# A change to a kernel

A Trainium2 kernel in Tile for eight cores. Each change is traced through the code before it is run; then its result is given, and at the end why.

## The inputs

From the reference program:

~~~python
D_MODEL = 1024
BATCH = 1
SEQ = 256
DEPTH = 2
D_MIX = D_MODEL
GLA_HEADS = 4
GLA_DV = D_MIX // 2 // GLA_HEADS
GLA_DK = GLA_DV // 2
GLA_RANK = 16
GLA_GATE_NORM = 16.0
HG_HEADS = 4
HG_DK = 128
HG_DV = D_MIX // 2 // HG_HEADS
CHUNK = 64
D_FF_DENSE = 2816
N_EXPERTS = 8
TOP_K = 2
D_FF_EXPERT = 3584
PLE_DIM = 256
EPS = 1e-6
HEAD_EPS = 1e-5
F_MIN = 1e-6
GLA_QK = GLA_HEADS * GLA_DK
GLA_V = GLA_HEADS * GLA_DV
HG_K = HG_HEADS * HG_DK
HG_V = HG_HEADS * HG_DV
IN_SPLIT_SIZES = (GLA_QK, GLA_QK, GLA_V, GLA_V, GLA_RANK, GLA_RANK,
                  HG_K, HG_K, HG_K, HG_V, HG_V)
D_IN_PROJ = sum(IN_SPLIT_SIZES)
kernel_name = "hybrid_gla_hgrn2_moe_bidir_encoder"
_drawn_inputs = setup_float32
def setup_float32(seed: int = 0) -> dict:
    key = jax.random.key(0)
    ks = jax.random.split(key, 24)
    f32 = jnp.float32
    def nrm(k, shape, fan_in):
        return jax.random.normal(k, shape, f32) * (fan_in ** -0.5)
    def gain(k, shape):
        return 1.0 + 0.05 * jax.random.normal(k, shape, f32)
    n_dense = (DEPTH + 1) // 2
    n_moe = DEPTH // 2
    return {
        "x": jax.random.normal(ks[0], (BATCH, SEQ, D_MODEL), f32),
        "p": jax.random.normal(ks[1], (DEPTH, BATCH, SEQ, PLE_DIM), f32),
        "w_in": nrm(ks[2], (DEPTH, D_MODEL, D_IN_PROJ), D_MODEL),
        "gla_wg2": nrm(ks[3], (DEPTH, 2, GLA_RANK, GLA_QK), GLA_RANK),
        "gla_bg": 0.1 * jax.random.normal(ks[4], (DEPTH, 2, GLA_QK), f32),
        "hg_lb_logits": jax.random.normal(ks[5], (DEPTH, 2, HG_K), f32),
        "gla_onorm": gain(ks[6], (DEPTH, GLA_DV)),
        "hg_onorm": gain(ks[7], (DEPTH, HG_DV)),
        "w_out": nrm(ks[8], (DEPTH, D_MIX, D_MODEL), D_MIX),
        "norm_mix": gain(ks[9], (DEPTH, D_MODEL)),
        "norm_ffn": gain(ks[10], (DEPTH, D_MODEL)),
        "w_dense_gate": nrm(ks[11], (n_dense, D_MODEL, D_FF_DENSE), D_MODEL),
        "w_dense_up": nrm(ks[12], (n_dense, D_MODEL, D_FF_DENSE), D_MODEL),
        "w_dense_down": nrm(ks[13], (n_dense, D_FF_DENSE, D_MODEL), D_FF_DENSE),
        "w_router": nrm(ks[14], (n_moe, D_MODEL, N_EXPERTS), D_MODEL),
        "w_exp_gate": nrm(ks[15], (n_moe, N_EXPERTS, D_MODEL, D_FF_EXPERT), D_MODEL),
        "w_exp_up": nrm(ks[16], (n_moe, N_EXPERTS, D_MODEL, D_FF_EXPERT), D_MODEL),
        "w_exp_down": nrm(ks[17], (n_moe, N_EXPERTS, D_FF_EXPERT, D_MODEL), D_FF_EXPERT),
        "w_ple_proj": nrm(ks[18], (DEPTH, PLE_DIM, D_MODEL), PLE_DIM),
        "w_ple_gate": nrm(ks[19], (DEPTH, D_MODEL, D_MODEL), D_MODEL),
        "norm_ple": gain(ks[20], (DEPTH, D_MODEL)),
        "norm_final": gain(ks[21], (D_MODEL,)),
    }
def setup_float32(seed=0):
    import zlib
    import numpy as np
    out = dict(_drawn_inputs(seed))
    spreads = {}
    factors = {}
    for name, (base, spread) in spreads.items():
        noise = np.random.default_rng([zlib.crc32(name.encode()), seed]).standard_normal(out[name].shape)
        drawn = base * np.exp(spread * noise) if base else spread * noise
        out[name] = __import__('jax').numpy.asarray(drawn.astype(out[name].dtype))
    for name, factor in factors.items():
        out[name] = (out[name] * factor).astype(out[name].dtype)
    return out
def setup_inputs():
    return {k: jnp.asarray(v).astype(jnp.bfloat16) for k, v in setup_float32(0).items()}
~~~

## The kernel

This version passes the check below. Parts that the changes do not touch are left out, as marked.

~~~python
import numpy as np
import concourse.bass as bass
from concourse import mybir
BF = mybir.dt.bfloat16
F32 = mybir.dt.float32
AF = mybir.ActivationFunctionType
ALU = mybir.AluOpType
EX = ("core_a", "core_b", "hbm")
GROUPS = [list(range(8))]
D = 1024
HALVES = (64, 32, 16, 8, 4)
def input_shard_spec():
# ... lines 13 to 42 left out
        on = np.ones((128, 128), np.float32)
# ... lines 44 to 46 left out
        out.append(np.concatenate(cols, axis=1))
    return np.stack(out)
def kernel(tc, ins, outs):
# ... lines 50 to 53 left out
    NPL = 16
# ... lines 55 to 69 left out
    ):
# ... lines 71 to 79 left out
        def issue(budget=1e9, after=None):
            while jobs and budget > 0.4:
                o, a = jobs.pop(0)
                budget -= cost(o)
                d = nc.sync.dma_start(out=o, in_=a)
                if after is not None:
                    tc.add_manual_dep(
                        d.ins, after.ins.name, mybir.DependencyInfo(mybir.DependencyClass.Sync, mybir.DependencyReason.DATA), reason="loads beside the exchange"
                    )
                    after = None
        sdma = nc.scalar.dma_start
        def yone():
# ... lines 92 to 100 stand in the diff
        nc.sync.dma_start(out=xt[:, 0, :], in_=ins["x"][0, 0:128, :])
        sdma(out=xt[:, 1, :], in_=ins["x"][0, 128:256, :])
        def load_win(l):
            w = wp.tile([128, 8, 784], BF, name="win", tag="win")
            src = ins["w_in"][l].rearrange("(k p) c -> p k c", p=128)
# ... lines 106 to 122 left out
        def load_square(name, l, tag):
            w = wp.tile([128, 8, 1024], BF, name=tag, tag=tag)
            src = ins[name][l].rearrange("(k p) c -> p k c", p=128)
# ... lines 126 to 132 left out
        idn = keep.tile([128, 128], BF, name="idn")
        sdma(out=idn[:], in_=eye[:, :])
        rows = keep.tile([128, 128], BF, name="rows")
        wide = keep.tile([128, 512], BF, name="wide")
# ... lines 137 to 149 left out
        dc = keep.tile([128, NPL, 128], BF, name="dc")
# ... lines 151 to 162 left out
        wr = keep.tile([128, 8, 8], BF, name="wr")
# ... lines 164 to 168 left out
        wout0 = load_square("w_out", 0, "wout")
        wdg = wp.tile([128, 8, 352], BF, name="wdg")
        dma(out=wdg[:], in_=ins["w_dense_gate"][0].rearrange("(k p) f -> p k f", p=128))
        wdu = wp.tile([128, 8, 352], BF, name="wdu")
        dma(out=wdu[:], in_=ins["w_dense_up"][0].rearrange("(k p) f -> p k f", p=128))
        wdd = wp.tile([128, 3, 1024], BF, name="wdd")
        dma(out=wdd[:, 0:2, :], in_=ins["w_dense_down"][0, 0:256, :].rearrange("(k p) c -> p k c", p=128))
        dma(out=wdd[0:96, 2, :], in_=ins["w_dense_down"][0, 256:352, :])
# ... lines 177 to 182 stand in the diff
        nc.vector.memset(onesv[:], 1.0 / 128)
        epsD = keep.tile([128, 1], F32, name="epsD")
        nc.vector.memset(epsD[:], 1e-6)
        epsH = keep.tile([128, 1], F32, name="epsH")
        nc.vector.memset(epsH[:], 1e-5)
        vecs = keep.tile([128, 128], F32, name="vecs")
        mixw = keep.tile([128, 16], F32, name="mixw")
        def warm(n):
# ... lines 191 to 196 stand in the diff
        nfin = vecs[:, 48:56]
        def rstd_of(ps, eps, dst, scale=1.0):
            nc.scalar.activation(dst, ps, AF.Ln, bias=eps, scale=scale)
            nc.scalar.activation(dst, dst, AF.Exp, scale=-0.5)
# ... lines 201 to 207 stand in the diff
        nc.vector.tensor_tensor_reduce(junk2[:], xt[:, 1, :], xt[:, 1, :], 1.0, 0.0, ALU.mult, ALU.add, ss[:, 1:2])
        rs = wk.tile([128, 2], F32, name="rs")
        rstd_of(ss[:], epsD[:], rs[:], scale=1.0 / 1024)
        nc.vector.tensor_copy(mixw[:], pt[:, 0:16])
        xs = wk2.tile([128, 2, 1024], BF, name="xs", tag="sm1")
        for j in range(2):
            nc.vector.tensor_scalar(xs[:, j, :], xt[:, j, :], rs[:, j : j + 1], None, ALU.mult)
        uT = wk.tile([128, 8, 256], BF, name="uT", tag="t4b")
# ... lines 216 to 223 left out
        hres = keep.tile([128, 8, 32], F32, name="hres")
        hf = hres[:].rearrange("p k t -> p (k t)")
# ... lines 226 to 239 left out
        def lower_bounds():
# ... lines 241 to 257 left out
            nc.vector.tensor_tensor(lbt[:, 3, :], lbt[:, 1, :], lbt[:, 2, :], ALU.mult)
        def local_norm(wvec, dst):
            sq = wk2.tile([128, 8, 32], BF, name="sq")
            nc.vector.tensor_tensor(sq[:], hres[:], hres[:], ALU.mult)
            p = one()
            for k in range(8):
                nc.tensor.matmul(p[:, 0:32], onesd[:], sq[:, k, :], start=k == 0, stop=k == 7)
            rr = wk2.tile([128, 32], F32, name="rr")
# ... lines 266 to 276 stand in the diff
            ph = one()
            for j in range(2):
                for k in range(8):
                    mm(ph[:, 128 * j : 128 * j + 128], u(k, j), win[:, k, 144:272], start=k == 0, stop=k == 7)
# ... lines 281 to 283 left out
            pga = one()
# ... lines 285 to 287 left out
            pk = one()
            for c, w0, sw in ((0, 16, 0), (128, 16, 1), (256, 80, 0)):
                for k in range(8):
                    for j in range(2):
                        mm(pk[64 * j : 64 * j + 64, c : c + 128], win[:, k, w0 : w0 + 64], u(k, 1 - j if sw else j), start=k == 0, stop=k == 7, tile_position=(0, 64 * j))
            gm = wk2.tile([128, 3, 128], F32, name="gm")
            nc.scalar.activation(gm[:, 1, :], ga, AF.Abs)
            nc.vector.tensor_scalar(gm[:, 0, :], ga, -460.0, 0.0, ALU.max, ALU.min)
            nc.scalar.activation(gm[:, 1, :], gm[:, 1, :], AF.Exp, scale=-1.0)
            nc.scalar.activation(gm[:, 2, :], gm[:, 1, :], AF.Ln, bias=1.0)
            gg = wk2.tile([128, 2, 64], BF, name="gg")
            nc.vector.tensor_tensor(gg[:].rearrange("p a b -> p (a b)"), gm[:, 0, :], gm[:, 2, :], ALU.subtract)
            zz = [wk.tile([128, 1024], F32, name=n, tag=n) for n in ("z", "e", "sg")]
# ... lines 301 to 307 stand in the diff
            if l == 0:
# ... lines 309 to 323 stand in the diff
                else:
                    mm(pes[0][:, 0:128], lw, dc[:, 1, :], start=True, stop=True, **pos)
                    mm(pes[0][:, 128:256], lw, dc[:, 0, :], start=True, stop=True, **pos)
                    mm(pes[0][:, 256:512], lw, dc[:, 3:5, :], start=True, stop=True, **pos)
                mm(pes[1], lw, dc[:, 5:9, :], start=True, stop=True, **pos)
# ... lines 329 to 341 stand in the diff
            b7 = [128, 7, 128]
# ... lines 343 to 372 stand in the diff
                sl = slice(128 * j, 128 * j + 128)
                nc.vector.tensor_tensor(qt2[:, j], ehg[j][:, 1:8, :], hq[:, sl].unsqueeze(1).to_broadcast(b7), ALU.mult)
                nc.vector.tensor_tensor(kt2[:, j], ehg[j][:, 0:7, :], hk[:, sl].unsqueeze(1).to_broadcast(b7), ALU.mult)
            pl = [(2, 1), (3, 2), (4, 3), (5, 4), (6, 5), (0, 6)]
            def scores(kx_, kk, qq, sm, j):
                p1 = one()
                p2 = one()
                mm(p2[:, 0:128], kx_, qq(0), start=True, stop=True)
                for i in range(2):
                    mm(p2[:, 128 + 128 * i : 256 + 128 * i], kk(pl[4 + i][0]), qq(pl[4 + i][1]), start=True, stop=True)
                for i in range(4):
                    mm(p1[:, 128 * i : 128 * i + 128], kk(pl[i][0]), qq(pl[i][1]), start=True, stop=True)
                raw = wk2.tile([128, 2, 128], BF, name="raw", bufs=2)
                nc.scalar.copy(raw[:].rearrange("p a b -> p (a b)"), p2[:, 128:384])
                nc.gpsimd.tensor_tensor(sm[:, j, 5:7, :], raw[:], dc[:, 13:15, :], ALU.mult)
                nc.scalar.activation(sm[:, j, 4, :], p2[:, 0:128], AF.Copy, scale=fwdcol if j else bwdcol)
                nc.vector.tensor_tensor(sm[:, j, 0:4, :], p1[:].rearrange("p (a b) -> p a b", b=128), dc[:, 9:13, :], ALU.mult)
                return p2
# ... lines 391 to 405 stand in the diff
            pv = one()
            for j in range(2):
                for k in range(8):
# ... lines 409 to 475 stand in the diff
            nc.vector.tensor_tensor(
                gz[:].rearrange("p (m t) -> p m t", t=32), pg[:, 0:256].rearrange("p (m t) -> p m t", t=32), rr[:].unsqueeze(1).to_broadcast([128, 8, 32]), ALU.mult
            )
            nc.scalar.activation(gz[:], gz[:], AF.Tanh, scale=0.5)
# ... lines 480 to 527 stand in the diff
            def load_unit(fp, tag=None):
                if tag == "dense":
                    t = [wp.tile([128, 2048], BF, name="u" + x, tag=x)[:] for x in ("wdg", "wdu", "wdd")]
                elif tag:
# ... lines 532 to 537 left out
                ed_ = t[2].rearrange("p (k c) -> p k c", c=1024)
                for t_, w_ in ((eg_, wge), (eu_, wue)):
                    for h in range(2):
                        dma(out=t_[:, 4 * h : 4 * h + 4, :], in_=w_[:, 4 * h : 4 * h + 4, 256 * fp : 256 * fp + 256])
# ... lines 542 to 547 stand in the diff
                    issue(7.9, sent)
                    own_tokens()
                else:
                    units.append(load_unit(5, "win"))
                    issue(7.4, sent)
            ple0 = []
# ... lines 554 to 556 left out
            vi = local_norm(nffn(0), v[:])
            win1 = load_win(1)
            def beside_v0():
# ... lines 560 to 606 stand in the diff
            units.append(load_unit(6, "wout"))
            for fp in range(7, 13):
# ... lines 609 to 637 stand in the diff
            for j in range(2):
                nc.vector.max(mx[:, j, :], lg[:, j, :])
            b28 = [128, 2, 8]
            nc.vector.tensor_tensor(ex[:, 0], lg[:], mx[:, :, 0:1].to_broadcast(b28), ALU.subtract)
# ... lines 642 to 648 stand in the diff
            nc.vector.tensor_tensor(ex[:, 1], ex[:, 1], sel[:].unsqueeze(1).to_broadcast(b28), ALU.mult)
            mown = sc[:, 2, :]
            nc.vector.reduce_sum(mown, ex[:, 1], axis=mybir.AxisListType.X)
            mbf = wk.tile([128, 2], BF, name="mbf")
            nc.vector.tensor_copy(mbf[:], mown)
            ppos = one()
# ... lines 655 to 659 left out
            pos = wk.tile([128, 4], F32, name="pos")
            nc.vector.tensor_copy(pos[:, 0:3], ppos[:, 0:3])
            cnt = wk.tile([128, 1], mybir.dt.int32, name="cnt")
            nc.vector.tensor_copy(cnt[:], pos[:, 2:3])
            gow = sc[:, 3, :]
            nc.vector.tensor_tensor(ex[:, 0], ex[:, 0], ex[:, 1], ALU.mult)
            nc.vector.reduce_sum(gow, ex[:, 0], axis=mybir.AxisListType.X)
# ... lines 667 to 673 stand in the diff
                sgt = wk.tile([128, 2, n], BF, name="sgt", tag="sgt")
                for j in range(2):
                    nc.vector.tensor_scalar(st[:, j, :], iot[:, i0 : i0 + n], pos[:, j : j + 1], mown[:, j : j + 1], ALU.is_equal, ALU.mult)
                vg = wk.tile([128, 8, n], BF, name="vg", tag="t2a")
                pvs = [one(), one()]
                for k in range(8):
                    for j in range(2):
                        mm(pvs[k // 4][:, 128 * (k % 4) : 128 * (k % 4) + n], vtok[:, j, 128 * k : 128 * k + 128], st[:, j, :], start=j == 0, stop=j == 1)
# ... lines 682 to 685 left out
                pg = one()
# ... lines 687 to 714 left out
                ys = wk.tile([128, 1024], BF, name="ys", tag="t4b")
                nc.scalar.copy(ys[0:n, 0:512], yp[0][0:n, :])
                nc.vector.tensor_copy(ys[0:n, 512:1024], yp[1][0:n, :])
                for mp in range(4):
                    pd = one()
# ... lines 720 to 733 stand in the diff
                u = load_unit(fp)
                issue()
                jobs.extend(kept)
# ... lines 737 to 739 left out
            prs = [ple_proj(1, ple1[1])]
            with tc.If(many > CAP):
                expert_pass(CAP, 128, reload)
# ... lines 743 to 758 stand in the diff
~~~

## The check

Each version is built for the chip and then run in the instruction-level simulator with its race detector on. The run must end, and the outputs must be finite and agree with the reference within bounds. A version can fail by a data race, a semaphore race, a deadlock, NaN or inf, wrong values, a read of memory that it has not written, or a refusal by the build. The simulator fills memory that was never written with NaN and refuses most reads of bytes that still belong to an earlier tile. Tile gives a tile its slot at its first write; tiles of one tag take their slots in the order in which the code first writes them, while other ready work may be reordered; a deadlock over slots is found when the kernel is built.

## Change 1, to the kernel above

~~~diff
--- before.py
+++ after.py
@@ -92,9 +92,10 @@
             return pp.tile([128, 512], F32, name="y", tag="y", bufs=2)
         def one():
             return pp.tile([128, 512], F32, name="b", tag="b", bufs=6)
-        recv_o = [keep.tile([128, 8, 3, 32], BF, name=f"recv_o{l}") for l in range(2)]
-        recv_v = [keep.tile([128, 8, 8, 32], BF, name="recv_v")] * 2
-        recv_p = [keep.tile([128, 8, 8, 32], BF, name="recv_p")] * 2
+        recv_a = [keep.tile([128, 8, 2, 32], BF, name=f"recv_a{l}") for l in range(2)]
+        recv_b = [keep.tile([128, 8, 32], BF, name=f"recv_b{l}") for l in range(2)]
+        recv_v = keep.tile([128, 8, 8, 32], BF, name="recv_v")
+        recv_p = [keep.tile([128, 8, 4, 32], BF, name=f"recv_p{h}") for h in range(2)]
         recv_u = keep.tile([128, 8, 8, 32], BF, name="recv_u")
         recv_f = recv_u[:].rearrange("p k r t -> p k (r t)")
         xt = wk2.tile([128, 2, 1024], BF, name="xt", tag="sm0")
@@ -177,6 +178,8 @@
         issue()
         ones = keep.tile([128, 128], BF, name="ones")
         nc.vector.memset(ones[:], 1.0)
+        zer = keep.tile([1, 128], BF, name="zer")
+        nc.vector.memset(zer[:], 0.0)
         onesd = keep.tile([128, 128], BF, name="onesd")
         nc.vector.memset(onesd[:], 1.0 / 1024)
         onesv = keep.tile([128, 128], BF, name="onesv")
@@ -191,6 +194,9 @@
             p = one()
             for i in range(n):
                 nc.tensor.matmul(p[:], onesd[:], wide[:], start=True, stop=True)
+        def opened(p, n, parts=128):
+            nc.tensor.matmul(p[0:parts, 0:n], zer[:, 0:parts], wide[0:1, 0:n], start=True, stop=False)
+            return p
         nmix = lambda l, k: mixw[:, 8 * l + k : 8 * l + k + 1]
         nffn = lambda l: vecs[:, 16 + 8 * l : 24 + 8 * l]
         nple = lambda l: vecs[:, 32 + 8 * l : 40 + 8 * l]
@@ -201,7 +207,7 @@
         ss = wk.tile([128, 2], F32, name="ss")
         junk = wk.tile([128, 1024], BF, name="junk", tag="t2a")
         junk2 = wk2.tile([128, 1024], BF, name="junk2", tag="sm1")
-        warm(13)
+        warm(9)
         pt = one()
         nc.tensor.matmul(pt[:, 0:16], rows[0:16, :], idn[0:16, 0:16], start=True, stop=True)
         nc.scalar.activation(junk[:], xt[:, 0, :], AF.Square, accum_out=ss[:, 0:1])
@@ -266,11 +272,14 @@
             rstd_of(p[:, 0:32], epsD[:], rr[:])
             hw = wk2.tile([128, 8, 32], F32, name="hw")
             nc.gpsimd.tensor_tensor(hw[:], hres[:], wvec.unsqueeze(2).to_broadcast([128, 8, 32]), ALU.mult)
-            return nc.vector.tensor_tensor(dst, hw[:], rr[:].unsqueeze(1).to_broadcast([128, 8, 32]), ALU.mult)
+            for h in range(2):
+                i = nc.vector.tensor_tensor(dst[:, 4 * h : 4 * h + 4], hw[:, 4 * h : 4 * h + 4], rr[:].unsqueeze(1).to_broadcast([128, 4, 32]), ALU.mult)
+            return i
         def mixer(l, u, win, g2, wout):
             mm = nc.tensor.matmul
             as3 = lambda a: a.rearrange("p (s t) -> p s t", t=32)
-            send = wk2.tile([128, 8, 3, 32], BF, name="send")
+            send_a = wk2.tile([128, 8, 2, 32], BF, name="send_a")
+            send_b = wk2.tile([128, 8, 32], BF, name="send_b")
             pa = one()
             for k in range(8):
                 mm(pa[0:16, 0:256], win[:, k, 0:16], u(k), start=k == 0, stop=k == 7)
@@ -301,7 +310,7 @@
             z, e, sg = zz
             gh = wk2.tile([128, 2, 128], BF, name="gh")
             ghf = gh[:].rearrange("p a b -> p (a b)")
-            t4 = slice(768, 1024)
+            t1, t2, t4 = slice(512, 768), slice(0, 512), slice(768, 1024)
             nc.vector.tensor_scalar(z[:, t4], ph[:, 0:256], -44.0, None, ALU.max)
             nc.scalar.activation(e[:, t4], z[:, t4], AF.Exp, scale=-1.0)
             nc.scalar.activation(sg[:, t4], e[:, t4], AF.Ln, bias=1.0)
@@ -309,15 +318,12 @@
                 nc.vector.tensor_scalar(ghf, sg[:, t4], -1.0, float(np.log(1e-6)), ALU.mult, ALU.max)
             else:
                 nc.scalar.activation(sg[:, t4], sg[:, t4], AF.Exp, scale=-1.0)
-            def forget_tail():
                 s3 = sg[:, t4].rearrange("p (a b) -> p a b", a=2)
                 nc.vector.tensor_tensor(s3, s3, lbt[:, 3:4, :].to_broadcast([128, 2, 128]), ALU.mult)
                 nc.vector.tensor_tensor(s3, s3, lbt[:, 2:3, :].to_broadcast([128, 2, 128]), ALU.add)
                 nc.vector.tensor_scalar(sg[:, t4], sg[:, t4], 1e-6, None, ALU.max)
-                nc.scalar.activation(ghf, sg[:, t4], AF.Ln)
             gkq = wk2.tile([128, 3, 128], BF, name="gkq")
-            nc.vector.tensor_copy(gkq[:, 0:2, :].rearrange("p a b -> p (a b)"), pk[:, 0:256])
-            nc.scalar.activation(gkq[:, 2, :], pk[:, 256:384], AF.Copy, scale=0.125)
+            nc.vector.tensor_copy(gkq[:].rearrange("p a b -> p (a b)"), pk[:, 0:384])
             def exps(pes, lw, j, pos):
                 if j == 0:
                     mm(pes[0], lw, dc[:, 1:5, :], start=True, stop=True, **pos)
@@ -329,13 +335,37 @@
             pe = [yone(), yone()]
             for j in range(2):
                 exps([p[64 * j : 64 * j + 64, :] for p in pe], gg[:, j, :], j, dict(tile_position=(0, 64 * j)))
+            px = one()
             for j in range(2):
-                mm(pk[64 * j : 64 * j + 64, 384:512], gg[:, 1 - j, :], dc[:, 0 if j == 0 else 2, :], start=True, stop=True, tile_position=(0, 64 * j))
+                mm(px[64 * j : 64 * j + 64, 0:128], gg[:, 1 - j, :], dc[:, 0 if j == 0 else 2, :], start=True, stop=True, tile_position=(0, 64 * j))
+            ehg = []
+            def hg_exps(j):
+                ps = [yone(), yone()] if j else [one(), one()]
+                exps([p[:] for p in ps], gh[:, j, :], j, {})
+                return ps
+            def hg_decays(ps):
+                eh = wk2.tile([128, 8, 128], BF, name="ee", bufs=3)
+                for i in range(2):
+                    nc.scalar.activation(eh[:, 4 * i : 4 * i + 4, :].rearrange("p a b -> p (a b)"), ps[i][:], AF.Exp)
+                ehg.append(eh)
+            if l == 0:
+                pe0 = hg_exps(0)
+            pf = one()
+            for o, c0 in ((0, 144), (256, 272)):
+                for k in range(8):
+                    mm(pf[:, o : o + 256], win[:, k, c0 : c0 + 128], u(k), start=k == 0, stop=k == 7)
+            pr = one()
+            for k in range(8):
+                mm(pr[:, 0:256], win[:, k, 656:784], u(k), start=k == 0, stop=k == 7)
             ee = wk2.tile([128, 8, 128], BF, name="ee", bufs=3)
             for i in range(2):
                 nc.scalar.activation(ee[:, 4 * i : 4 * i + 4, :].rearrange("p a b -> p (a b)"), pe[i][:], AF.Exp, scale=1.0 / 16)
+            if l:
+                nc.scalar.activation(ghf, sg[:, t4], AF.Ln)
+            else:
+                hg_decays(pe0)
             ex = wk2.tile([128, 128], BF, name="ex")
-            nc.scalar.activation(ex[:], pk[:, 384:512], AF.Exp, scale=1.0 / 16)
+            nc.scalar.activation(ex[:], px[:, 0:128], AF.Exp, scale=1.0 / 16)
             qt = wk2.tile([128, 1, 7, 128], BF, name="qt")
             kt = wk2.tile([128, 1, 7, 128], BF, name="kt")
             kx = wk2.tile([128, 128], BF, name="kx")
@@ -343,30 +373,25 @@
             nc.vector.tensor_tensor(qt[:, 0], ee[:, 1:8, :], gkq[:, 2:3, :].to_broadcast(b7), ALU.mult)
             nc.vector.tensor_tensor(kt[:, 0], ee[:, 0:7, :], gkq[:, 0:1, :].to_broadcast(b7), ALU.mult)
             nc.gpsimd.tensor_tensor(kx[:], ex[:], gkq[:, 1, :], ALU.mult)
-            pf = one()
-            for o, c0 in ((0, 144), (256, 272)):
-                for k in range(8):
-                    mm(pf[:, o : o + 256], win[:, k, c0 : c0 + 128], u(k), start=k == 0, stop=k == 7)
-            if l:
-                forget_tail()
             hq = wk2.tile([128, 256], BF, name="hq")
             hk = wk2.tile([128, 256], BF, name="hk")
-            t2 = slice(0, 512)
             nc.vector.tensor_scalar(z[:, t2], pf[:], -44.0, None, ALU.max)
-            nc.scalar.activation(e[:, t2], z[:, t2], AF.Exp, scale=-1.0)
-            nc.scalar.activation(sg[:, t2], e[:, t2], AF.Ln, bias=1.0)
-            nc.scalar.activation(sg[:, t2], sg[:, t2], AF.Exp, scale=-1.0)
+            nc.vector.tensor_scalar(z[:, t1], pr[:, 0:256], -44.0, None, ALU.max)
+            for t in (t2, t1):
+                nc.scalar.activation(e[:, t], z[:, t], AF.Exp, scale=-1.0)
+            for t in (t2, t1):
+                nc.scalar.activation(sg[:, t], e[:, t], AF.Ln, bias=1.0)
+            for t in (t2, t1):
+                nc.scalar.activation(sg[:, t], sg[:, t], AF.Exp, scale=-1.0)
             omlb = 1.0 if l == 0 else lbc[:, 3:4]
             nc.vector.scalar_tensor_tensor(hk[:], e[:, 0:256], omlb, sg[:, 0:256], ALU.mult, ALU.mult)
             nc.vector.scalar_tensor_tensor(hq[:], z[:, 256:512], 128.0**-0.5, sg[:, 256:512], ALU.mult, ALU.mult)
-            ehg = []
-            for j in range(2):
-                pe = [yone(), yone()] if j else [one(), one()]
-                exps([p[:] for p in pe], gh[:, j, :], j, {})
-                eh = wk2.tile([128, 8, 128], BF, name="ee", bufs=3)
-                for i in range(2):
-                    nc.scalar.activation(eh[:, 4 * i : 4 * i + 4, :].rearrange("p a b -> p (a b)"), pe[i][:], AF.Exp)
-                ehg.append(eh)
+            if l:
+                hg_decays(hg_exps(0))
+            hg_decays(hg_exps(1))
+            if l == 0:
+                head_gains()
+            nc.vector.scalar_tensor_tensor(send_a[:, :, 1, :], as3(z[:, t1]), wrow[l][:], as3(sg[:, t1]), ALU.mult, ALU.mult)
             qt2 = wk2.tile([128, 2, 7, 128], BF, name="qt2")
             kt2 = wk2.tile([128, 2, 7, 128], BF, name="kt2")
             def planes(j):
@@ -391,15 +416,14 @@
             def attend(kind, p2, sm, j):
                 vo = 128 * kind
                 o = p2[:, 384:512]
-                for i in range(7):
+                for i in (0, 1, 2, 3, 4, 5, 6):
                     mm(o, vv[:, 1 - j if i == 4 else j, vo : vo + 128], sm[:, j, i, :], start=i == 0, stop=i == 6)
-                return nc.scalar.copy(send[:, 4 * j : 4 * j + 4, kind, :], as3(o))
+                if kind:
+                    return nc.scalar.copy(send_b[:, 4 * j : 4 * j + 4, :], as3(o))
+                return nc.scalar.activation(send_a[:, 4 * j : 4 * j + 4, 0, :], as3(o), AF.Copy, scale=0.125)
             sm = [wk2.tile([128, 2, 7, 128], BF, name=f"sm{i}", tag=f"sm{i}") for i in range(2)]
             sg0 = lambda j: scores(kx[64 * j : 64 * j + 64, :], lambda i: kt[64 * j : 64 * j + 64, 0, i, :], lambda i: qt[64 * j : 64 * j + 64, 0, i, :], sm[0], j)
             sh0 = lambda j: scores(kt2[:, 1 - j, 1, :], lambda i: kt2[:, j, i, :], lambda i: qt2[:, j, i, :], sm[1], j)
-            t1 = slice(512, 768)
-            if l == 0:
-                head_gains()
             pg = [sg0(0), sg0(1)]
             planes(0)
             planes(1)
@@ -409,67 +433,67 @@
                     mm(pv[:, 256 * j : 256 * j + 256], u(k, j), win[:, k, 400:656], start=k == 0, stop=k == 7)
             vv = wk2.tile([128, 2, 256], BF, name="vv")
             nc.scalar.copy(vv[:].rearrange("p a b -> p (a b)"), pv[:])
-            pr = one()
-            for k in range(8):
-                mm(pr[:, 0:256], win[:, k, 656:784], u(k), start=k == 0, stop=k == 7)
-            nc.vector.tensor_scalar(z[:, t1], pr[:, 0:256], -44.0, None, ALU.max)
-            nc.scalar.activation(e[:, t1], z[:, t1], AF.Exp, scale=-1.0)
-            nc.scalar.activation(sg[:, t1], e[:, t1], AF.Ln, bias=1.0)
-            nc.scalar.activation(sg[:, t1], sg[:, t1], AF.Exp, scale=-1.0)
+            attend(0, pg[0], sm[0], 0)
+            sent = attend(0, pg[1], sm[0], 1)
+            cc.remote_dma_broadcast_einops(
+                recv_a[l][:].rearrange("p r a b -> p r (a b)"), send_a[:].rearrange("p r a b -> p r (a b)"), remote_sem=sem["o%da" % l], rearrange="R p S f -> S p R f"
+            )
             ph0 = sh0(0)
-            attend(0, pg[0], sm[0], 0)
-            attend(0, pg[1], sm[0], 1)
             ph1 = sh0(1)
-            nc.vector.scalar_tensor_tensor(send[:, :, 2, :], as3(z[:, t1]), wrow[l][:], as3(sg[:, t1]), ALU.mult, ALU.mult)
             attend(1, ph0, sm[1], 0)
             sent = attend(1, ph1, sm[1], 1)
-            cc.remote_dma_broadcast_einops(
-                recv_o[l][:].rearrange("p r a b -> p r (a b)"), send[:].rearrange("p r a b -> p r (a b)"), remote_sem=sem["o%d" % l], rearrange="R p S f -> S p R f"
-            )
+            cc.remote_dma_broadcast_einops(recv_b[l][:], send_b[:], remote_sem=sem["o%db" % l], rearrange="R p S f -> S p R f")
             after_send(l, sent)
-            cc.wait_inc(sem["o%d" % l], 16, acquire=[recv_o[l][:]])
-            rv = recv_o[l][:].rearrange("p (h d) k t -> p h d k t", d=2)
-            o = wk2.tile([128, 4, 2, 32], F32, name="osum")
-            arrived["o%d" % l] = nc.vector.tensor_tensor(o[:], rv[:, :, 0, 0:2, :], rv[:, :, 1, 0:2, :], ALU.add)
-            osq = wk2.tile([128, 256], BF, name="osq")
-            of = o[:].rearrange("p a b t -> p (a b t)")
-            nc.vector.tensor_tensor(osq[:], of, of, ALU.mult)
+            cc.wait_inc(sem["o%da" % l], 16, acquire=[recv_a[l][:]])
+            cc.wait_inc(sem["o%db" % l], 16, acquire=[recv_b[l][:]])
+            ra = recv_a[l][:].rearrange("p (h d) k t -> p h d k t", d=2)
+            rb = recv_b[l][:].rearrange("p (h d) t -> p h d t", d=2)
+            b4 = lambda a: a.rearrange("p (h t) -> p h t", t=32)
             pn = one()
-            mm(pn[:, 0:256], onesv[:], osq[:], start=True, stop=True)
-            rr = wk2.tile([128, 256], F32, name="rr2")
-            rstd_of(pn[:, 0:256], epsH[:], rr[:])
+            pm = opened(one(), 256)
+            ys = []
             for kind in range(2):
-                nc.vector.tensor_tensor(o[:, :, kind, :], o[:, :, kind, :], rv[:, :, kind, 2, :], ALU.mult)
-            y = wk2.tile([128, 4, 2, 32], BF, name="y")
-            nc.vector.tensor_tensor(y[:].rearrange("p a b t -> p (a b t)"), of, rr[:], ALU.mult)
-            pm = one()
-            for m in range(8):
-                for c in range(8):
-                    mm(pm[:, 32 * m : 32 * m + 32], wout[:, c, 128 * m : 128 * m + 128], y[:, c % 4, c // 4, :], start=c == 0, stop=c == 7)
+                o = wk2.tile([128, 128], F32, name=f"osum{kind}")
+                osq = wk2.tile([128, 128], BF, name=f"osq{kind}")
+                rr = wk2.tile([128, 128], F32, name=f"rro{kind}")
+                y = wk2.tile([128, 4, 32], BF, name=f"y{kind}")
+                o0, o1 = (rb[:, :, 0, :], rb[:, :, 1, :]) if kind else (ra[:, :, 0, 0, :], ra[:, :, 1, 0, :])
+                nc.vector.tensor_tensor(b4(o[:]), o0, o1, ALU.add)
+                nc.vector.tensor_tensor(osq[:], o[:], o[:], ALU.mult)
+                pnk = pn[:, 128 * kind : 128 * kind + 128]
+                mm(pnk, onesv[:], osq[:], start=True, stop=True)
+                rstd_of(pnk, epsH[:], rr[:])
+                nc.vector.tensor_tensor(b4(o[:]), b4(o[:]), ra[:, :, kind, 1, :], ALU.mult)
+                nc.vector.tensor_tensor(y[:].rearrange("p a t -> p (a t)"), o[:], rr[:], ALU.mult)
+                ys.append(y)
+            for c in range(8):
+                for m in range(8):
+                    mm(pm[:, 32 * m : 32 * m + 32], wout[:, c, 128 * m : 128 * m + 128], ys[c // 4][:, c % 4, :], start=False, stop=c + m == 14)
             nc.vector.tensor_tensor(hf, hf, pm[:, 0:256], ALU.add)
         def ple_proj(l, pj):
             pr = one()
             for m in range(8):
                 for c in range(2):
                     nc.tensor.matmul(pr[:, 32 * m : 32 * m + 32], pj[:, c, 128 * m : 128 * m + 128], pT[:, l, c, :], start=c == 0, stop=c == 1)
-            prs = wk2.tile([128, 256], F32, name="prs", tag="osum")
+            prs = wk2.tile([128, 256], F32, name="prs", tag="gm")
             nc.scalar.activation(prs[:], pr[:, 0:256], AF.Copy, scale=0.5)
             return prs
-        def ple(l, w, prs):
+        def ple(l, w, prs, pg):
             mm = nc.tensor.matmul
             u3 = wk2.tile([128, 8, 32], BF, name="u3")
-            nc.vector.tensor_tensor(u3[:], hres[:], nple(l).unsqueeze(2).to_broadcast([128, 8, 32]), ALU.mult)
             sq = wk2.tile([128, 8, 32], BF, name="sq")
-            nc.scalar.activation(sq[:], hres[:], AF.Square)
+            for h in range(2):
+                H = slice(4 * h, 4 * h + 4)
+                nc.vector.tensor_tensor(u3[:, H], hres[:, H], nple(l)[:, H].unsqueeze(2).to_broadcast([128, 4, 32]), ALU.mult)
+                nc.scalar.activation(sq[:, H], hres[:, H], AF.Square)
             ps = one()
-            pg = one()
             rr = wk2.tile([128, 32], F32, name="rr")
-            for m in range(8):
-                for c in range(8):
-                    mm(pg[:, 32 * m : 32 * m + 32], w[:, c, 128 * m : 128 * m + 128], u3[:, c, :], start=c == 0, stop=c == 7)
-                if m == 2:
+            for c in range(8):
+                if c == 4:
                     for k in range(8):
                         mm(ps[:, 0:32], onesd[:], sq[:, k, :], start=k == 0, stop=k == 7)
+                for m in range(8):
+                    mm(pg[:, 32 * m : 32 * m + 32], w[:, c, 128 * m : 128 * m + 128], u3[:, c, :], start=False, stop=c + m == 14)
             rstd_of(ps[:, 0:32], epsD[:], rr[:])
             nc.scalar.preload_act_table_set("silu_and_others")
             gz = wk2.tile([128, 256], F32, name="gz")
@@ -480,48 +504,55 @@
             nc.scalar.preload_act_table_set("natural_log_exp_and_others")
             nc.vector.scalar_tensor_tensor(gz[:], gz[:], 1.0, prs[:], ALU.add, ALU.mult)
             nc.vector.tensor_tensor(hf, hf, gz[:], ALU.add)
-        arrived = {}
-        def gather(dst, src, name, pat="R p f -> S p R f", between=None):
-            cc.remote_dma_broadcast_einops(dst, src, remote_sem=sem[name], repeat=pat)
+        def gather(dst, src, name, pat="R p k t -> S p k R t", between=None):
+            for h in range(2):
+                H = slice(4 * h, 4 * h + 4)
+                cc.remote_dma_broadcast_einops(dst[:, H], src[:, H], remote_sem=sem[name + "ab"[h]], repeat=pat)
             if between:
                 between()
-            cc.wait_inc(sem[name], 16, acquire=[dst])
+            for h in range(2):
+                cc.wait_inc(sem[name + "ab"[h]], 16, acquire=[dst[:, 4 * h : 4 * h + 4]])
         def glu(dst, pg, n, parts):
             eg = wk2.tile([128, 256], F32, name="eg", bufs=2)
             P = slice(0, parts)
             nc.scalar.activation(eg[P, 0:n], pg[P, 0, :], AF.Silu)
             return nc.vector.tensor_tensor(dst, eg[P, 0:n], pg[P, 1, :], ALU.mult)
-        def fold_partials(l, part, between=None):
-            cc.remote_dma_broadcast_einops(recv_p[l][:].rearrange("p r a b -> p r (a b)"), part, remote_sem=sem["p%d" % l], rearrange="R p S f -> S p R f")
-            if between:
-                between()
-            cc.wait_inc(sem["p%d" % l], 16, acquire=[recv_p[l][:]])
-            p = one()
+        def send_partials(l, part, h):
+            cc.remote_dma_broadcast_einops(
+                recv_p[h][:].rearrange("p r a b -> p r (a b)"), part[h].rearrange("p r a b -> p r (a b)"), remote_sem=sem["p%d%s" % (l, "ab"[h])], rearrange="R p S f -> S p R f"
+            )
+        def fold_partials(l):
             n = 5 if l else 8
-            for r in range(n, 8):
-                nc.vector.tensor_tensor(hf, hf, recv_p[l][:, r].rearrange("p a b -> p (a b)"), ALU.add)
-            for r in range(n):
-                arrived["p%d" % l] = nc.tensor.matmul(p[:, 0:256], idn[:], recv_p[l][:, r].rearrange("p a b -> p (a b)"), start=r == 0, stop=r == n - 1)
-            nc.vector.tensor_tensor(hf, hf, p[:, 0:256], ALU.add)
+            for h in range(2):
+                cc.wait_inc(sem["p%d%s" % (l, "ab"[h])], 16, acquire=[recv_p[h][:]])
+            for h in range(2):
+                p = one()
+                hh = hf[:, 128 * h : 128 * h + 128]
+                rp = lambda r: recv_p[h][:, r].rearrange("p a b -> p (a b)")
+                for r in range(n, 8):
+                    nc.vector.tensor_tensor(hh, hh, rp(r), ALU.add)
+                for r in range(n):
+                    nc.tensor.matmul(p[:, 0:128], idn[:], rp(r), start=r == 0, stop=r == n - 1)
+                nc.vector.tensor_tensor(hh, hh, p[:, 0:128], ALU.add)
         wrow = [keep.tile([128, 1], F32, name=f"wrow{l}") for l in range(2)]
         fwdcol = keep.tile([128, 1], F32, name="fwdcol")[:]
         bwdcol = keep.tile([128, 1], F32, name="bwdcol")[:]
+        idm = keep.tile([128, 32], F32, name="idm")
         def head_gains():
             pt = one()
             nc.tensor.matmul(pt[:, 0:128], rows[:], idn[:], start=True, stop=True)
             nc.vector.tensor_copy(vecs[:], pt[:, 0:128])
             nc.vector.tensor_copy(fwdcol, dc[:, 15, 0:1])
+            nc.vector.reduce_sum(idm[:], idn[:].rearrange("p (q t) -> p t q", t=32), axis=mybir.AxisListType.X)
             nc.vector.tensor_copy(bwdcol, dc[:, 15, 1:2])
             for l in range(2):
                 nc.vector.tensor_tensor(wrow[l][:], vecs[:, 56 + l : 57 + l], fwdcol, ALU.mult)
                 nc.vector.scalar_tensor_tensor(wrow[l][:], vecs[:, 58 + l : 59 + l], bwdcol, wrow[l][:], ALU.mult, ALU.add)
-        names = ["o0", "v0", "p0", "u", "o1", "v1", "p1", "f"]
-        shared = [recv_o[0][:], recv_o[1][:], recv_v[0][:], recv_p[0][:], recv_u[:]]
-        with tc.manual_schedule(engines={mybir.EngineType.SP, mybir.EngineType.Activation}), tc.collective(replica_groups=GROUPS, shared_outs=shared, sems=8) as cc:
+        names = [n + h for n in ("o0", "v0", "p0", "u", "o1", "v1", "p1", "f") for h in "ab"]
+        shared = [t[:] for t in recv_a + recv_b + recv_p + [recv_v, recv_u]]
+        with tc.manual_schedule(engines={mybir.EngineType.SP, mybir.EngineType.Activation, mybir.EngineType.PE}), tc.collective(replica_groups=GROUPS, shared_outs=shared, sems=16) as cc:
             sem = dict(zip(names, cc.sems))
-            flat = lambda a: a.rearrange("p a b -> p (a b)")
             flat2 = lambda a: a.rearrange("p a b -> p (a b)")
-            rall = lambda t: t[:].rearrange("p r a b -> p r (a b)")
             wge = ins["w_exp_gate"][0, 0].rearrange("(k p) f -> p k f", p=128)
             wue = ins["w_exp_up"][0, 0].rearrange("(k p) f -> p k f", p=128)
             wde = ins["w_exp_down"][0, 0].rearrange("(f p) c -> p f c", p=128)
@@ -542,6 +573,15 @@
                 for h in range(2):
                     dma(out=ed_[:, h, :], in_=wde[:, 2 * fp + h, :])
                 return eg_, eu_, ed_
+            def new_part():
+                both = wk2.tile([128, 2, 8, 4, 32], BF, name="part", tag="sm1")
+                return [both[:, h] for h in range(2)]
+            def store_part(part, mp, pd, add=False):
+                srcp = pd[:, 0:512].rearrange("p (m s t) -> p s m t", m=2, t=32)
+                dstp = part[mp // 2][:, :, 2 * (mp % 2) : 2 * (mp % 2) + 2, :]
+                if add:
+                    return nc.vector.tensor_tensor(dstp, dstp, srcp, ALU.add)
+                return (nc.vector.tensor_copy if mp % 2 else nc.scalar.copy)(dstp, srcp)
             def after_send(l, sent):
                 if l == 0:
                     ple0.extend(load_ple(0))
@@ -560,47 +600,53 @@
                 issue(12.4, vi)
                 lower_bounds()
                 nc.scalar.preload_act_table_set("silu_and_others")
-                warm(6)
-            gather(rall(recv_v[0]), flat(v[:]), "v0", between=beside_v0)
+                warm(4)
+                pgs.extend(opened(one(), 512, 96 if f == 2 else 128)[:].rearrange("p (a b) -> p a b", a=2) for f in range(3))
+                pds.extend(opened(p, 512) for p in (one(), one(), one(), yone()))
+            pgs = []
+            pds = []
+            gather(recv_v[:], v[:], "v0", between=beside_v0)
             hid = wk.tile([128, 3, 256], BF, name="hid", tag="hid")
-            for f in range(3):
-                n = 128 if f < 2 else 96
-                pg = one()[:].rearrange("p (a b) -> p a b", a=2)
-                for i, w in enumerate((wdg, wdu)):
-                    for k in range(8):
-                        nc.tensor.matmul(pg[0:n, i, :], w[:, k, 128 * f : 128 * f + n], recv_v[0][:, :, k, :], start=k == 0, stop=k == 7)
-                glu(hid[0:n, f, :], pg, 256, n)
-            part = wk2.tile([128, 8, 8, 32], BF, name="part", tag="sm1")
+            for h in range(2):
+                for f in range(3):
+                    n = 128 if f < 2 else 96
+                    for i, w in enumerate((wdg, wdu)):
+                        for k in range(4 * h, 4 * h + 4):
+                            nc.tensor.matmul(pgs[f][0:n, i, :], w[:, k, 128 * f : 128 * f + n], flat2(recv_v[:, k]), start=False, stop=k == 7 and i == 1)
+                    if h:
+                        glu(hid[0:n, f, :], pgs[f], 256, n)
+            part = new_part()
+            for fs in ((0, 1), (2,)):
+                for mp in range(4):
+                    pd = pds[mp]
+                    for i in range(2):
+                        m = 2 * mp + i
+                        for f in fs:
+                            n = 128 if f < 2 else 96
+                            nc.tensor.matmul(pd[:, 256 * i : 256 * i + 256], wdd[0:n, f, 128 * m : 128 * m + 128], hid[0:n, f, :], start=False, stop=f == 2 and i == 1)
             for mp in range(4):
-                pd = one()
-                for i in range(2):
-                    m = 2 * mp + i
-                    for f in range(3):
-                        n = 128 if f < 2 else 96
-                        nc.tensor.matmul(pd[:, 256 * i : 256 * i + 256], wdd[0:n, f, 128 * m : 128 * m + 128], hid[0:n, f, :], start=f == 0, stop=f == 2)
-                srcp = pd[:, 0:512].rearrange("p (m s t) -> p s m t", m=2, t=32)
-                dstp = part[:, :, 2 * mp : 2 * mp + 2, :]
+                pi = store_part(part, mp, pds[mp])
                 if mp % 2:
-                    pi = nc.vector.tensor_copy(dstp, srcp)
-                else:
-                    nc.scalar.copy(dstp, srcp)
+                    send_partials(0, part, mp // 2)
             nc.scalar.preload_act_table_set("natural_log_exp_and_others")
             wout1 = load_square("w_out", 1, "wout")
             units.append(load_unit(0))
             def beside_p0():
-                issue(9.6, pi)
+                issue(10.8, pi)
                 prs.append(ple_proj(0, ple0[1]))
                 warm(5)
             prs = []
-            fold_partials(0, rall(part), beside_p0)
-            ple(0, ple0[0], prs[0])
+            beside_p0()
+            pgate = opened(one(), 256)
+            fold_partials(0)
+            ple(0, ple0[0], prs[0], pgate)
             u1 = wk2.tile([128, 8, 32], BF, name="u1")
             ui = local_norm(vecs[:, 8:16], u1[:])
             units.extend([load_unit(1), load_unit(2), load_unit(3, "dense"), load_unit(4, "wple")])
             def beside_u():
                 issue(18.3, ui)
                 warm(8)
-            gather(recv_u[:], u1[:], "u", "R p k t -> S p k R t", between=beside_u)
+            gather(recv_u[:], u1[:], "u", between=beside_u)
             mixer(1, lambda k, j=None: flat2(recv_u[:, k]) if j is None else flat2(recv_u[:, k])[:, 128 * j : 128 * j + 128], *win1, wout1)
             v = wk2.tile([128, 8, 32], BF, name="v")
             vi = local_norm(nffn(1), v[:])
@@ -609,29 +655,30 @@
                 units.append(load_unit(fp, {10: "dense", 11: "win", 12: "wout"}.get(fp)))
             def beside_v1():
                 issue(after=vi)
+                prts.append(opened(one(), 16))
                 warm(8)
-            gather(recv_v[1][:], v[:], "v1", "R p k t -> S p k R t", between=beside_v1)
-            vT = lambda k, j: flat2(recv_v[1][:, k])[:, 128 * j : 128 * j + 128]
-            prt = one()
-            for j in range(2):
-                for k in range(8):
-                    nc.tensor.matmul(prt[:, 8 * j : 8 * j + 8], vT(k, j), wr[:, k, :], start=k == 0, stop=k == 7)
+            prts = []
+            gather(recv_v[:], v[:], "v1", between=beside_v1)
+            prt = prts[0]
+            vT = lambda k, j: flat2(recv_v[:, k])[:, 128 * j : 128 * j + 128]
+            vtok = wk2.tile([128, 2, 1024], BF, name="vtok", tag="sm0")
+            tok_copies = []
+            for i in range(2):
+                for j in range(2):
+                    for k in range(4 * i, 4 * i + 4):
+                        nc.tensor.matmul(prt[:, 8 * j : 8 * j + 8], vT(k, j), wr[:, k, :], start=False, stop=k == 7 and j == 1)
+                for j in range(2):
+                    pv = one()
+                    for k in range(4):
+                        nc.tensor.matmul(pv[:, 128 * k : 128 * k + 128], vT(4 * i + k, j), idn[:], start=True, stop=True)
+                    tok_copies.append((vtok[:, j, 512 * i : 512 * i + 512], pv[:]))
+            for d_, s_ in tok_copies[0:2]:
+                nc.scalar.copy(d_, s_)
             units.append(load_unit(13))
             ple1 = load_ple(1)
             issue(4.77 + 4.6)
             lg = wk.tile([128, 2, 8], F32, name="lg")
             nc.vector.tensor_copy(lg[:].rearrange("p a b -> p (a b)"), prt[:, 0:16])
-            vtok = wk2.tile([128, 2, 1024], BF, name="vtok", tag="sm0")
-            tok_copies = []
-            for j in range(2):
-                for i in range(2):
-                    pv = one()
-                    for k in range(4):
-                        nc.tensor.matmul(pv[:, 128 * k : 128 * k + 128], vT(4 * i + k, j), idn[:], start=True, stop=True)
-                    if i + j:
-                        tok_copies.append((vtok[:, j, 512 * i : 512 * i + 512], pv[:]))
-                    else:
-                        nc.scalar.copy(vtok[:, j, 512 * i : 512 * i + 512], pv[:])
             mx = wk.tile([128, 2, 8], F32, name="mx")
             sc = wk.tile([128, 5, 2], F32, name="sc")
             ex = wk.tile([128, 2, 2, 8], F32, name="ex")
@@ -642,7 +689,7 @@
             nc.vector.tensor_tensor(sc[:, 0, :], mx[:, :, 1], mx[:, :, 0], ALU.subtract)
             nc.scalar.activation(ex[:, 0], ex[:, 0], AF.Exp)
             nc.scalar.activation(sc[:, 1, :], sc[:, 0, :], AF.Exp)
-            for d_, s_ in tok_copies:
+            for d_, s_ in tok_copies[2:]:
                 nc.scalar.copy(d_, s_)
             nc.scalar.preload_act_table_set("silu_and_others")
             nc.vector.tensor_tensor(ex[:, 1], lg[:], mx[:, :, 1:2].to_broadcast(b28), ALU.is_ge)
@@ -667,7 +714,7 @@
             nc.vector.tensor_scalar(sc[:, 1, :], sc[:, 1, :], 1.0, None, ALU.add)
             nc.vector.reciprocal(sc[:, 4, :], sc[:, 1, :])
             nc.vector.tensor_tensor(gow, gow, sc[:, 4, :], ALU.mult)
-            part = wk2.tile([128, 8, 8, 32], BF, name="part", tag="sm1")
+            part = new_part()
             def expert_pass(i0, n, get_unit):
                 mm = nc.tensor.matmul
                 st = wk.tile([128, 2, n], BF, name="st", tag="st")
@@ -720,14 +767,7 @@
                     for i in range(2):
                         m = 2 * mp + i
                         mm(pd[:, 256 * i : 256 * i + 256], ys[0:n, 128 * m : 128 * m + 128], gt[0:n, :], start=True, stop=True)
-                    srcp = pd[:, 0:512].rearrange("p (m s t) -> p s m t", m=2, t=32)
-                    dstp = part[:, :, 2 * mp : 2 * mp + 2, :]
-                    if i0:
-                        nc.vector.tensor_tensor(dstp, dstp, srcp, ALU.add)
-                    elif mp % 2:
-                        nc.vector.tensor_copy(dstp, srcp)
-                    else:
-                        nc.scalar.copy(dstp, srcp)
+                    store_part(part, mp, pd, i0 > 0)
             def reload(fp):
                 kept = jobs[:]
                 del jobs[:]
@@ -743,16 +783,36 @@
                 with tc.If(many > CAP + 128):
                     expert_pass(CAP + 128, 128 - CAP, reload)
             nc.scalar.preload_act_table_set("natural_log_exp_and_others")
-            fold_partials(1, rall(part), issue)
-            ple(1, ple1[0], prs[0])
-            fin = wk2.tile([128, 8, 32], BF, name="fin")
-            local_norm(nfin, fin[:])
+            for h in range(2):
+                send_partials(1, part, h)
+            issue()
+            pgate = opened(one(), 256)
+            fold_partials(1)
+            ple(1, ple1[0], prs[0], pgate)
+            hw = wk2.tile([128, 8, 32], BF, name="v")
+            nc.gpsimd.tensor_tensor(hw[:], hres[:], nfin.unsqueeze(2).to_broadcast([128, 8, 32]), ALU.mult)
+            sq = wk2.tile([128, 8, 32], BF, name="sq")
+            nc.vector.tensor_tensor(sq[:], hres[:], hres[:], ALU.mult)
+            ps = one()
+            for k in range(8):
+                nc.tensor.matmul(ps[:, 0:32], onesd[:], sq[:, k, :], start=k == 0, stop=k == 7)
+            rr = wk2.tile([128, 32], F32, name="rr")
+            rt = wk.tile([128, 1], F32, name="rt")
+            nc.vector.tensor_tensor_reduce(rr[:], ps[:, 0:32], idm[:], 1.0, 0.0, ALU.mult, ALU.add, rt[:])
+            rstd_of(rt[:], epsD[:], rt[:])
             pf = one()
             for k in range(8):
                 q = k // 2
-                nc.tensor.matmul(pf[32 * q : 32 * q + 32, 128 * (k % 2) : 128 * (k % 2) + 128], fin[:, k, :], idn[:], start=True, stop=True, tile_position=(0, 32 * q))
+                nc.tensor.matmul(pf[32 * q : 32 * q + 32, 128 * (k % 2) : 128 * (k % 2) + 128], hw[:, k, :], idn[:], start=True, stop=True, tile_position=(0, 32 * q))
             fo = wk2.tile([128, 256], BF, name="fo")
-            nc.vector.tensor_copy(fo[:], pf[:, 0:256])
-            gather(recv_f, fo[:], "f")
+            for h in range(2):
+                P = slice(64 * h, 64 * h + 64)
+                if h:
+                    nc.scalar.activation(fo[P, :], pf[P, 0:256], AF.Copy, scale=rt[P, 0:1])
+                else:
+                    nc.vector.tensor_scalar(fo[P, :], pf[P, 0:256], rt[P, 0:1], None, ALU.mult)
+                cc.remote_dma_broadcast_einops(recv_f[P], fo[P, :], remote_sem=sem["f" + "ab"[h]], repeat="R p f -> S p R f")
+            for h in range(2):
+                cc.wait_inc(sem["f" + "ab"[h]], 16, acquire=[recv_f[64 * h : 64 * h + 64]])
         for q in range(4):
             nc.sync.dma_start(out=out[0, :, 256 * q : 256 * q + 256].rearrange("(r t) c -> t r c", t=32), in_=recv_f[32 * q : 32 * q + 32])
~~~

### Trace

1. Hunks in order.
 - Receive tiles: `recv_o` splits into `recv_a`/`recv_b` per layer, `recv_p` into two halves, and `recv_v`, already one tile, is no longer wrapped in a list.
 - `zer` and `opened` are added; `warm` counts change.
 - `local_norm` writes `dst` in two halves.
 - `mixer`: `send` splits into `send_a`/`send_b`, the forget tail goes inline, `px` gets its own bank, projections and exps are reordered, and 0.125 moves from q to the output.
 - Output norm runs per kind, with `pm` opened early.
 - `ple` takes an opened `pg`; `prs` uses tag `gm`.
 - `gather`, partials and fold go by halves, with 16 semaphores; PE joins the manual schedule.
 - Dense FFN uses `pgs`/`pds`; the router uses `prts`; `vtok` copies are reordered.
 - The final norm is folded into a per-token scale `rt`, using `idm`.

2. Does `opened` give a valid accumulation base? It multiplies `zer[:, 0:parts]` (K=1, memset 0) by `wide[0:1, 0:n]` with `start=True, stop=False`. `wide` is filled in left-out lines, and `warm` already streams all of it. The Trainium skill says a first matmul clears bits over the bank and its written quadrants, then overwrites and sets the bits of its columns. Later `start=False` writes therefore add to zero. `pgs[2]` opens 96 partitions and is written on 96; `pm` opens 256 columns and is written on 8×32; `prt` opens 16 and uses 16. No later `start=True` lands in these banks while they are open: `pn`, `ps` and `pv` are other tiles. This closes, provided the unseen fill is finite.

3. Do the stop flags fall last? `c + m == 14` holds only at c=7, m=7. In `pgs`, `k == 7 and i == 1` comes after wdg's k=7. In `pds`, `f == 2 and i == 1` is each bank's last matmul. In `prt`, i=1, j=1, k=7 is last. One group spans the bank each time, and the skill says `last_mm` has no observable effect.

4. PSUM slots with PE in program order: can PE block itself? Tag `b` has 6 slots and `y` has 2.
 - In `beside_v0`, `warm(4)` is unread and frees. `pgs` then takes 3 `b`, `pds` 3 `b` and 1 `y`: exactly six.
 - The next `one()` on PE is in `ple_proj`, after all `pds` matmuls. The glu reads free `pgs` and `store_part` frees `pds`; neither needs a later PE instruction. This closes.

5. Mixer layer 0 slots: `pa, ph, pga, pk, px`, then `pe0` takes the sixth and a seventh, then `pf` and `pr`. The last three need releases of `pa`, `ph`, `pga`, whose printed readers (the z clamp, `gm`) depend only on earlier PE work. `hg_exps(1)` takes both `y` slots, freed by the `ee` exps, which ACT issues before `hg_decays`. ACT runs `ee`, `hg_decays(pe0)`, `ex`, and all inputs precede in PE order. Layer 1 has `ghf` Ln on ACT before `hg_exps(0)`, so `gh` is written first. Then `scores` twice makes four tiles and `pv` a fifth; the matmuls of the two kind 0 attends come before those of `sh0` in PE order. No cycle appears.

6. Tag `ee`, bufs=3: first writes are `ee`, eh0, eh1, in that order in both layers, and `ehg` is [0, 1]. Is `forget_tail` complete? Its three DVE lines land under `else`, and the Ln moved under `if l`.

7. Values in attention: all of `gkq` is copied unscaled, and `attend(0)` applies `scale=0.125` on the copy. The output is linear in q and the decay planes do not use that factor, so the result matches. `hq` keeps its own `128**-0.5`.

8. Output norm indices: `ra` splits r into (h d). Kind 0 sums `ra[..., 0, 0]` and `ra[..., 1, 0]`; kind 1 sums `rb`. The gate is `ra[:, :, kind, 1, :]`, formerly `rv[:, :, kind, 2, :]`. `ys[c // 4][:, c % 4]` equals the old `y[:, c % 4, c // 4]`. Good. `wrow` is written by `head_gains()`, called before `send_a[:, :, 1, :]`.

9. Partials: mp=0,1 fill `part[0]` blocks 0:2 and 2:4; mp=2,3 fill `part[1]`. The shape [128, 8, 2, 32] matches `srcp`. The send at mp=1 covers only half 0. The fold uses `hf[:, 128h:128h+128]`, which is k=4h..4h+3, matching m. Layer 1 adds r=5..7 on DVE and r=0..4 on PE. Correct.

10. Cross-core reuse: `recv_p` is written for p1 while a peer may still read p0? A core sends p1 only after receiving v1 from that peer, which follows the peer's fold of p0, u1 and mixer. `recv_v` for v1 follows receipt of both o1 halves; the peer's o1 depends on its own p0 fold, which includes its own partial and hence its v0 reads. `recv_u` for f follows p1 receipt, after the peer's mixer reads. Each half has its own semaphore, awaited at 16 before any read; sixteen names are zipped with `sems=16`.

11. `recv_v` layout is now k, r, t with `S p k R t`. `flat2(recv_v[:, k])` is [128, 256] in token order, and both the dense and router readers use it.

12. Tags: `prs` is 1024 bytes in `gm`'s 1536. It is written after mixer 0's `gm` reads and consumed in `ple(0)` before mixer 1's `gm`; this is no circular wait. Final `hw` takes tag `v` with the same shape, after v1's send. Added SBUF is `zer` 256 bytes, `idm` 128 and a small `rt`; the rest balances.

13. `vtok`: `prt` plus four `pv` are five live banks, and `ppos` is the sixth. The first two copies are i=0; the others follow on ACT after Exps that depend only on `lg`. No PE wait closes a loop.

14. Final: `idm[p, t]` sums `idn` over q, giving 1 where p%32==t. `rt[p]` is thus the mean square of token p%32, and row 32q+t of `pf` is that token, so the scale is correct. DVE scales partitions 0-63 and ACT 64-127. They are different quadrants, which the skill says may be accessed together. `tensor_tensor_reduce` has one PSUM input, legal on VectorE. The halves cover partitions 0-127 before the stores.

15. Removed names `arrived`, `flat`, `rall`: no printed line still uses them. Left-out lines cannot settle more.

16. No fault is met. The riskiest new access is the start=False accumulation onto opened banks with exactly six `b` slots held. It is closed by the `opened` start=True write and by `one()` being called next only after `pds` is done. The forecast is that the version passes.

Verdict before the run: it passes the check (chance of passing: 77 in 100).

### Result

The version passed the check.

## Why change 1 passed

A near version deadlocked:

~~~text
concourse.bass_interp.DeadlockException: Deadlock detected!
Tile b_758 (needed by I-759, InstMatmult from kernel.py::196) is waiting for a slot of tag 'b' (without tag= or offset=, a tile's tag is its name) of pool 'ps' (bufs=6); all of that tag's slots are held by b_744, b_746, b_748, b_750, b_751, b_752.
If the tiles on a line above must be live at the same time, raise bufs= for their tag or give some of them another tag.
Core 0, ins I-760, InstMatmult from kernel.py::196 deadlocked waiting for instruction I-759, InstMatmult from kernel.py::196 to start in instruction I-760
[cut]
~~~

From that version to this one:

~~~diff
--- before.py
+++ after.py
@@ -195,6 +195,6 @@
             for i in range(n):
                 nc.tensor.matmul(p[:], onesd[:], wide[:], start=True, stop=True)
-        def opened(p, n):
-            nc.tensor.matmul(p[:, 0:n], zer[:], wide[0:1, 0:n], start=True, stop=False)
+        def opened(p, n, parts=128):
+            nc.tensor.matmul(p[0:parts, 0:n], zer[:, 0:parts], wide[0:1, 0:n], start=True, stop=False)
             return p
         nmix = lambda l, k: mixw[:, 8 * l + k : 8 * l + k + 1]
@@ -601,7 +601,7 @@
                 lower_bounds()
                 nc.scalar.preload_act_table_set("silu_and_others")
-                pgs.extend(opened(one(), 512)[:].rearrange("p (a b) -> p a b", a=2) for f in range(3))
+                warm(4)
+                pgs.extend(opened(one(), 512, 96 if f == 2 else 128)[:].rearrange("p (a b) -> p a b", a=2) for f in range(3))
                 pds.extend(opened(p, 512) for p in (one(), one(), one(), yone()))
-                warm(4)
             pgs = []
             pds = []
~~~

The tightest place is tag `b` (six slots) in `beside_v0`. There `pgs` opens three `b` tiles, and `pds` opens three more `b` and one `y`: exactly six `b`, all held until the `glu` and `store_part` reads that follow the v0 wait. PE is in `manual_schedule`, so its instructions keep the written order.

In this version `warm(4)` comes before those opens. Its tile is written, is read by nobody, and can be released before the sixth open needs a slot.

The near version put `warm(4)` after the opens. Its matmul needed a seventh `b`. The message shows this: `b_758`, needed by an InstMatmult, waits while six tiles hold the tag, and I-760 waits behind I-759. The holders could be freed only by reads that need later PE matmuls (`start=False` into `pgs`, then `pds`), which sit behind the warm matmul on PE. The line it names, kernel.py::196, is by the diff's line numbers the matmul inside `warm`. The message gives the six holders only as numbers, but the code fixes them: tiles of one tag are first written in code order, so the three `b` tiles of `pgs` and the three of `pds` precede the warm tile, and none of them can be released before it.

The deciding rule, slots per tag, comes from the message and the code's `bufs=6`. The same diff also narrows `pgs[2]` to 96 partitions, which the deadlock does not concern.

On a chip. No chip run of this version is shown, and a pass in the simulator leaves that open.

The trace in hindsight. The forecast was right. Step 4 decided it: "exactly six", with the warm tile freed first and the next `one()` after the `pds` matmuls. That matches the near version's six holders.

Step 13's count, "`prt` plus four `pv` are five live banks, and `ppos` is the sixth", is an upper bound that fits the six slots: `ppos` needs values computed from `lg`, so `prt` has been read by then. The count leaves out the `warm(8)` tile written between `prt` and the `pv` tiles; nobody reads it, so the conclusion holds.

Step 12's "the rest balances" is not summed there, and it is slightly off. By the printed shapes `part`, `send`, `recv_o`, `recv_p`, `osum`, `osq`, `rr2` (now `rro`) and `y` keep their bytes per partition, but `fin`, 512 bytes, is gone, so the rest shrinks; the conclusion stands.

Steps 2 and 5 rest partly on left-out lines (the `wide` fill, the reader of `pa`, and the lines that write `pga` and name it `ga`). The pass settles those doubts for the simulator.

To carry over. When PSUM tiles are opened early under a fixed PE order, count the tag's slots held at each later PE write, scratch warm-up tiles included, until the reads that release them can run.
